# A change to a kernel

A Trainium2 kernel in Tile. Each change is traced through the code before it is run; then its result is given, and at the end why.

## The inputs

From the reference program:

~~~python
D_MODEL = 1024
BATCH = 1
SEQ = 1024
DEPTH = 1
ATTN_HEADS = 4
HEAD_DIM = 64
V_HEAD_DIM = 2 * HEAD_DIM
ATTN_WIDTH = ATTN_HEADS * V_HEAD_DIM
QK_WIDTH = ATTN_HEADS * 2 * HEAD_DIM
ROT_DIM = HEAD_DIM // 4
ROPE_THETA = 500000.0
Q_BLOCK = 128
LAMBDA_INIT_SCALE = 0.1
SSM_WIDTH = D_MODEL // 2
SSM_GROUP = 16
SSM_GROUPS = SSM_WIDTH // SSM_GROUP
SSM_STATE = 64
DT_MIN = 1e-3
DT_MAX = 1e-1
EPS = 1e-6
IN_SIZES = (QK_WIDTH, QK_WIDTH, ATTN_WIDTH, ATTN_WIDTH, SSM_WIDTH, SSM_WIDTH, D_MODEL, D_MODEL)
IN_WIDTH = sum(IN_SIZES)
IN_OFFSETS = tuple(int(o) for o in np.cumsum(IN_SIZES)[:-1])
kernel_name = "hybrid_diffattn_s5_encoder_block"
~~~

The reference program's inputs, by name, type and shape:

~~~text
x: float32 [1, 1024, 1024]
c: float32 [1, 1024]
positions: int32 [1, 1024]
w_ada: float32 [1, 1024, 3072]
b_ada: float32 [1, 3072]
g_pre: float32 [1, 1024]
w_in: float32 [1, 1024, 5120]
lam_qk: float32 [1, 4, 64]
g_subln: float32 [1, 128]
ssm_lam_re: float32 [1, 2, 32, 64]
ssm_lam_im: float32 [1, 2, 32, 64]
ssm_log_dt: float32 [1, 2, 32]
ssm_b_re: float32 [1, 2, 32, 64, 16]
ssm_b_im: float32 [1, 2, 32, 64, 16]
ssm_c_re: float32 [1, 2, 32, 16, 64]
ssm_c_im: float32 [1, 2, 32, 16, 64]
ssm_d: float32 [1, 512]
w_glu: float32 [1, 512, 512]
b_glu: float32 [1, 512]
w_up_attn: float32 [1, 512, 1024]
w_up_ssm: float32 [1, 512, 1024]
w_out: float32 [1, 1024, 1024]
g_final: float32 [1024]
~~~

## The kernel

This version passes the check below. Parts that the changes do not touch are left out, as marked.

~~~python
import math
from collections import deque
from contextlib import ExitStack
import concourse.bass as bass
import concourse.tile as tile
from concourse import mybir
from concourse._compat import with_exitstack
F32 = mybir.dt.float32
F32R = mybir.dt.float32r
I32 = mybir.dt.int32
AF = mybir.ActivationFunctionType
ALU = mybir.AluOpType
AX = mybir.AxisListType
PSUM = bass.MemoryType.PSUM
DRAM = bass.MemoryType.DRAM
P = 128
D = 1024
S = 1024
KD = D // P
T = 8
# ... lines 21 to 30 left out
START = (
    "q0 i q1 a0 q2 v0 s0 q3 s1 t00 a1 g0 q4 t01 e00V g1 v1 t10 e01A t11 g2 q5 s2 s3 w4 t20 a2 e10A v2 t21 "
    "e11A t30 s4 q6 t31 s5 t40 e20A e31V e21A t41 c0 p0 q7 c0 c0 c0 a3 t50 c0 d4 e30A v3 k0 e40A t51 e41A "
    "s6 p1 e50A x0 e51A c1 c1 h00 c1 t60 H0 c1 d5 t61 e60V k1 H1 s7 m0000 x1 e61A t70 L0 W3 h10 t71 X "
# ... lines 35 to 62 left out
):
    nc = tc.nc
    V, A, G, PE, SP = nc.vector, nc.scalar, nc.gpsimd, nc.tensor, nc.sync
    def tt(o, a, b, op, e=None):
        (e or V).tensor_tensor(out=o, in0=a, in1=b, op=op)
    def mul(o, a, b, e=None):
        tt(o, a, b, ALU.mult, e)
    def add(o, a, b, e=None):
# ... lines 71 to 73 left out
    def ts(o, a, s1, s2, op0, op1=None, e=None):
        if op1 is None:
# ... lines 76 to 78 left out
    def stt(o, a, s, b, op0, op1):
        V.scalar_tensor_tensor(out=o, in0=a, scalar=s, in1=b, op0=op0, op1=op1)
    def act(o, i, f, **kw):
        A.activation(out=o, in_=i, func=f, **kw)
    def f32(ap):
        return ap.bitcast(F32)
    def split(hi, lo, src, lo_eng=None):
        act(hi, src, AF.Copy)
        sub(lo, src, f32(hi), lo_eng)
    pp = ctx.enter_context(tc.tile_pool(name="pp", bufs=1, side="left"))
    ps_mm = ctx.enter_context(tc.tile_pool(name="ps_mm", bufs=2, space=PSUM, side="left"))
    dr = ctx.enter_context(tc.tile_pool(name="dr", bufs=1, space=DRAM))
    cst = pp.tile([P, C_W], F32, name="cst")
    ident = cst[:, C_ID:C_ID + P]
    ones = pp.tile([P, 1], F32, name="ones")
    cols = pp.tile([P, 48], F32, name="cols")
    lamc = pp.tile([P, 1], F32, name="lamc")
    silc = pp.tile([P, KD], F32, name="silc")
    CC, CG, CB, CBG, CSUB = 0, 8, 16, 40, 44
# ... lines 98 to 103 left out
    ofd = dr.tile([4, P, S], F32, name="ofd")
    gad = dr.tile([8, P, S], F32, name="gad")
    zad = dr.tile([4, P, S], F32, name="zad")
# ... lines 107 to 114 left out
    for b in range(4):
        plan.append((w0, OU + b * P, 8))
    for b in range(4):
        plan.append((w0, OZS + b * P, 8))
    for b in range(4):
        plan.append((w0, OZA + b * P, 8))
    for m in range(8):
        plan.append((w0, OGS + m * P, 8))
    for m in range(GA1):
        plan.append((w0, OGA + m * P, 8))
    for n in range(2):
        plan.append((w_glu[0], n * 2 * P, 4))
    for m in range(4):
        plan.append((w_up_ssm[0], m * 2 * P, 4))
    for o in (OQ, OK, OV):
        plan.append((w0, o, 8))
    for h in range(1, 4):
        for o in (OQ, OK, OV):
            plan.append((w0, o + h * P, 8))
    for m in range(GA1, 8):
        plan.append((w0, OGA + m * P, 8))
    for m in range(4):
        plan.append((w_up_attn[0], m * 2 * P, 4))
    w_state = {"load": 0, "split": 0, "get": 0, "eng": V}
    w_raw, w_hl = {}, {}
    def w_load(t=None):
# ... lines 141 to 145 left out
        if t is None:
            t = pp.tile([P, 8 * P], F32, tag="wr", bufs=2, name="wr")
        SP.dma_start(out=t[:].rearrange("p (k n) -> p k n", k=k), in_=src[:, c0:c0 + n].rearrange("(k p) n -> p k n", p=P))
        w_raw[i] = t
        w_state["load"] += 1
    def w_split():
        i = w_state["split"]
# ... lines 153 to 155 left out
        h = pp.tile([P, 8 * P], F32R, tag="wh", bufs=2, name="wh")
        l = pp.tile([P, 8 * P], F32R, tag="wl", bufs=2, name="wl")
        split(h, l, r, w_state["eng"])
        k = plan[i][2]
        w_hl[i] = tuple(t[:].rearrange("p (k n) -> p k n", k=k) for t in (h, l))
        w_state["split"] += 1
    def w_get(c0=None):
        i = w_state["get"]
        assert c0 is None or plan[i][1] == c0, (i, plan[i][1], c0)
        while w_state["load"] <= i:
            w_load()
        while w_state["split"] <= i:
# ... lines 168 to 170 left out
    def w_ahead():
        i = w_state["get"]
        while w_state["split"] <= min(i, len(plan) - 1):
            while w_state["load"] <= w_state["split"]:
# ... lines 175 to 180 left out
        for hf in range(2):
            ps = (pool or ps_mm).tile([P, 512], F32, tag="mm", name="mm")
# ... lines 183 to 196 left out
    def run_all(g):
        for _ in g:
            pass
    def drive(main, fill):
        budget = 0.0
        for q in main:
            budget += q or 0.1
            while budget > 0:
                w = next(fill, None)
                if w is None:
# ... lines 207 to 212 left out
    def rr_merge(*gs):
        gs = list(gs)
        while gs:
            for g in list(gs):
                if next(g, gs) is gs:
# ... lines 218 to 220 left out
    def rsqrt_gen(pool, ss, n, scale, tg, res):
# ... lines 222 to 225 left out
        res.append(y)
        ts(v, ss, scale, EPS, ALU.mult, ALU.add)
# ... lines 228 to 232 left out
        for _ in range(3):
            mul(t, y, y)
            yield
            stt(t, t, -0.5, v, ALU.mult, ALU.mult)
            yield
            stt(y, t, 1.5, y, ALU.add, ALU.mult)
            yield
    def exp_precise(pool, dst, src, n, tg="ex"):
# ... lines 241 to 251 left out
        stt(r, k, -LN2HI, xc, ALU.mult, ALU.add)
        yield
        stt(r, k, -LN2LO, r, ALU.mult, ALU.add)
# ... lines 255 to 258 left out
        for n, q in enumerate((720, 120, 24, 6, 2, 1)):
            stt(p, p, 1.0 / q, r, ALU.add, ALU.mult)
# ... lines 261 to 269 left out
    def sincos(pool, s, co, th, n):
# ... lines 271 to 274 left out
        for sh in (16, 6, 0):
# ... lines 276 to 280 left out
            for pc in (p1, p2, p3):
                stt(r, k, -pc, src, ALU.mult, ALU.add)
# ... lines 283 to 293 left out
        for q1, q2 in ((-5040, -40320), (120, 720), (-6, -24)):
            stt(s, s, 1.0 / q1, w, ALU.add, ALU.mult)
            stt(co, co, 1.0 / q2, w, ALU.add, ALU.mult)
            yield
        stt(s, s, 1.0, r, ALU.add, ALU.mult)
        stt(co, co, 0.5, w, ALU.add, ALU.mult)
        yield
        for _ in range(2):
            ts(k, co, -1.0, 1.0, ALU.mult, ALU.add)
            stt(co, s, 2.0, s, ALU.mult, ALU.mult)
            yield
            stt(s, s, 2.0, k, ALU.mult, ALU.mult)
# ... lines 306 to 315 left out
    def limit(g, n):
        for _ in range(n):
            if next(g, g) is g:
                return
            yield
    def bc(ap, axis, shape):
        return ap.unsqueeze(axis).to_broadcast(shape)
    def startup():
# ... lines 324 to 326 left out
        xq = tc.alloc_tile_pool(name="xq", bufs=1, side="right")
# ... lines 328 to 342 left out
        def load_x(t):
            xt.append(xq.tile([P, D], F32, tag="x", bufs=T, name="x"))
            SP.dma_start(out=xt[t], in_=xv[t])
        def load_wa(k):
# ... lines 347 to 349 left out
            for a in range(2):
                SP.dma_start(out=w[:, :, a], in_=wav[:, :, a * D + k * P:a * D + k * P + P])
        SP.dma_start(out=cst, in_=cst_in)
# ... lines 353 to 359 left out
        A.dma_start(out=rows[CSUB:CSUB + 1, :], in_=g_subln)
# ... lines 361 to 373 left out
        for q in range(4):
            G.dma_start(out=dd[32 * q:32 * q + 32], in_=dv[q].partition_broadcast(32))
        G.dma_start(out=lq, in_=lam_qk[0].partition_broadcast(P))
# ... lines 377 to 389 left out
            V.tensor_copy(out=pr, in_=pr_.pop("ps")[:, 0:96].rearrange("p (a g) -> p a g", a=3))
# ... lines 391 to 411 left out
        def csq(o_r, o_i, i_r, i_i, t):
            mul(t, i_i, i_i)
            mul(o_r, i_r, i_r)
            stt(o_i, i_r, 2.0, i_i, ALU.mult, ALU.mult)
# ... lines 416 to 430 left out
        def seed(tab, m):
            G.memset(tab[:, 0, 0], 1.0)
            G.memset(tab[:, 1, 0], 0.0)
# ... lines 434 to 437 left out
        def params_b():
            mag, sn, co, lr, li, den = (small[k] for k in ("mag", "sn", "co", "lr", "li", "den"))
            are, aim = sb("are"), sb("aim")
# ... lines 441 to 473 left out
            def e_pow():
                cur = (co, sn)
                t0 = sb("et0")
                for q in range(8):
# ... lines 478 to 480 left out
                    if q >= 2:
                        es.append(nxt)
                    if q == 1:
                        half.append(nxt)
# ... lines 485 to 491 left out
            for _ in rr_merge(coef(), w_tab(), e_pow(), r8_gen()):
# ... lines 493 to 516 left out
            for _ in rr_merge(r_tab(tb), h_tab(tc_), f_gen()):
# ... lines 518 to 520 left out
            mul(dd, dd, bc(cst[:, C_EYE:C_EYE + 16], 1, [P, 8, 16]), G)
            yield
        def put_tabs():
# ... lines 524 to 526 left out
            act(wt[0:64], small["wn"][0:64], AF.Copy)
            act(wt[64:P], small["wn"][64:P, :, ::-1, :], AF.Copy)
            yield 4.0
            for dst, nm in ((rb, "rbn"), (ra, "ran")):
                src = small[nm]
                act(dst[:, 0], src[:, 0], AF.Copy)
                act(dst[0:64, 1], src[0:64, 1], AF.Copy)
                act(dst[64:P, 1], src[64:P, 1], AF.Copy, scale=-1.0)
                yield 0.1
            tabs.update(wt=wt, rb=rb, ra=ra)
        def lam_gen():
# ... lines 538 to 543 left out
            V.tensor_reduce(out=ls, in_=lp, axis=AX.X, op=ALU.add)
# ... lines 545 to 552 left out
        def params_c():
            s2 = s2p[0]
            bn = [s2.tile([32, 2, 1024], F32, tag="bn", bufs=2, name="bn") for _ in range(2)]
            cn = [s2.tile([P, 4, 2, 64], F32, tag="cn", bufs=2, name="cn") for _ in range(2)]
            for i, (bsrc, csrc) in enumerate(((b_re, c_re), (b_im, c_im))):
                SP.dma_start(out=bn[i], in_=bsrc[0].rearrange("d g p h -> g d (p h)"))
                for d in range(2):
                    SP.dma_start(out=cn[i][:, :, d, :], in_=csrc[0, d].rearrange("(t g) h p -> (g h) t p", t=4))
# ... lines 561 to 563 left out
            G.memset(bz, 0.0)
            yield 4.0
            for i in range(2):
# ... lines 567 to 570 left out
                act(bs[:, i], ps[:].rearrange("p (h g) -> p h g", h=16), AF.Copy)
# ... lines 572 to 575 left out
                act(bc_[:, i, :, :, 1], ps[:].rearrange("p (g h) -> p g h", h=16), AF.Copy)
# ... lines 577 to 579 left out
        def params_d():
# ... lines 581 to 591 left out
            for i in range(2):
                for d in range(2):
                    act(bz[64 * d:64 * d + 64, i, :, d, :], bb[64 * d:64 * d + 64, i].rearrange("p h g -> p g h"), AF.Copy,
                        scale=1.0 - 2.0 * i)
# ... lines 596 to 600 left out
        def acc(k):
# ... lines 602 to 607 left out
            else:
                stt(a, w[:, kk], silc[:, kk:kk + 1], a, ALU.mult, ALU.add)
# ... lines 610 to 620 left out
        def h_sc(k):
            ps = hps.pop(k)
            sc = st.tile([P, 2], F32, tag="sc", bufs=3, name="sc")
            b = cols[:, CB + k:CB + k + 9:8]
# ... lines 625 to 629 left out
            ts(sc[:, 1:2], ps[:, 3:4], b[:, 1:2], cols[:, CG + k:CG + k + 1], ALU.add, ALU.mult)
# ... lines 631 to 633 left out
        ss = xq.tile([P, 8], F32, name="ss")
        def sq(t):
            act(junk, xt[t], AF.Square, accum_out=ss[:, t:t + 1])
# ... lines 637 to 639 left out
        def rs_act(sl):
            act(rs[:, sl], ss[:, sl], AF.Sqrt, scale=1.0 / D, bias=eps[:, 0:1])
        def rs_vec(sl):
            y, v, t = rs[:, sl], rv[:, sl], rt[:, sl]
            ts(v, ss[:, sl], 1.0 / D, EPS, ALU.mult, ALU.add)
# ... lines 645 to 648 left out
            stt(t, t, -0.5, v, ALU.mult, ALU.mult)
            yield
            stt(y, t, 1.5, y, ALU.add, ALU.mult)
# ... lines 652 to 654 left out
        def scale(t):
            ts(xt[t], xt[t], rs[:, t:t + 1], None, ALU.mult)
        def turn(t, k4):
# ... lines 658 to 661 left out
                ps = ps_mm.tile([P, 512], F32, tag="mm", name="mm")
# ... lines 663 to 665 left out
        def ev(t, k4, e):
            o, i = xnT[:, k4 * 4:k4 * 4 + 4, t * P:t * P + P], pss.pop((t, k4))[:].rearrange("p (k j) -> p k j", k=4)
            if e is V:
                V.tensor_copy(out=o, in_=i)
            else:
                act(o, i, AF.Copy)
        def w_tile(i, part):
            if i == 2:
                return st.tile([P, 8 * P], F32R, tag="w2" + part, bufs=1, name="w2" + part)
            return pp.tile([P, 8 * P], F32R, tag="w" + part, bufs=2, name="w" + part)
        def w_hi(i):
            wu[i] = [w_tile(i, "h")]
            act(wu[i][0], w_raw[i], AF.Copy)
        def w_lo(i):
            wu[i].append(w_tile(i, "l"))
            sub(wu[i][1], w_raw.pop(i), f32(wu[i][0]))
            if i < 3:
                w_state["split"] = w_state["get"] = max(i + 1, w_state["get"])
            else:
                w_hl[i] = tuple(t[:].rearrange("p (k n) -> p k n", k=8) for t in wu[i])
                w_state["split"] = i + 1
        hid = {}
        def h_hi(k, hf):
# ... lines 689 to 692 left out
            act(hid["hh"][:, k, sl], xnT[:, k, sl], AF.Identity, scale=s[:, 1:2], bias=s[:, 0:1])
# ... lines 694 to 697 left out
        def h_full(k):
            s = hsc.pop(k)
            act(xnT[:, k, :], xnT[:, k, :], AF.Identity, scale=s[:, 1:2], bias=s[:, 0:1])
        def h_lo(k):
            sub(hid["hl"][:, k, :], xnT[:, k, :], f32(hid["hh"][:, k, :]))
        def warm(n):
            ps = last["tp"]
            for _ in range(n):
# ... lines 706 to 713 left out
                upd[b, hf] = ps_mm.tile([P, 512], F32, tag="mm", name="mm") if b == 0 else psx.tile([P, 512], F32, tag="u4", bufs=4, name="u4")
            left[b, hf] -= 1
            PE.matmul(out=upd[b, hf], lhsT=w[:, k, :], rhs=hid[r][:, k, hf * 512:hf * 512 + 512], start=first, stop=(left[b, hf] == 0))
        ps = tp()
        PE.transpose(ps[:, 0:45], rows, ident[0:45, 0:45])
        V.tensor_copy(out=cols[:, 0:45], in_=ps[:, 0:45])
        sgc = pq.tile([P, KD], F32, name="sgc")
        ts(sgc, cols[:, CC:CC + 8], -1.0, None, ALU.mult)
        ts(cols[:, CB + 8:CB + 16], cols[:, CB + 8:CB + 16], 1.0, None, ALU.add)
        ts(cols[:, CSUB:CSUB + 1], cols[:, CSUB:CSUB + 1], 1.0 - LAM_INIT, None, ALU.mult)
        def silu_c():
            run_all(exp_precise(pq, sgc, sgc, KD, "sx"))
            ts(sgc, sgc, 1.0, None, ALU.add)
            V.reciprocal(out=sgc, in_=sgc)
            mul(silc, cols[:, CC:CC + 8], sgc)
        RG = [slice(0, 2), slice(2, 4), slice(4, 6), slice(6, 8)]
        ENG = {"V": V, "A": A}
        steps = {
            "q": sq, "i": silu_c, "a": lambda g: rs_act(RG[g]), "v": lambda g: run_all(rs_vec(RG[g])), "s": scale, "t": turn,
            "e": lambda t, k4, e: ev(t, k4, ENG[e]), "H": w_hi, "L": w_lo, "p": h_pe, "c": acc, "k": h_k, "x": h_sc, "h": h_hi,
            "f": h_full, "l": h_lo, "m": mm, "w": warm, "d": load_wa, "X": x_done, "W": lambda i: w_load(),
# ... lines 735 to 737 left out
        for s in START.split():
# ... lines 739 to 743 left out
        def u_evac(b):
            t = pp.tile([P, S], F32, tag="stg", bufs=2, name="uT")
            def f(hf, sl, ps):
                tv = t[:].rearrange("p (t j) -> p t j", t=T)[:, 4 - 4 * hf:8 - 4 * hf]
                act(tv[:, ::-1], ps[:].rearrange("p (t j) -> p t j", t=4), AF.Copy)
                if hf == 1:
                    SP.dma_start(out=ud[b * P:b * P + P, :], in_=t)
# ... lines 751 to 756 left out
        def rest():
            w_state["eng"] = V
            sp2.append(tc.alloc_tile_pool(name="sp2", bufs=1, side="right"))
            s2p.append(tc.alloc_tile_pool(name="s2", bufs=1, side="right"))
            pc = params_c()
            yield next(pc)
# ... lines 763 to 768 left out
    def side_angles(rq):
        pi = rq.tile([P, T], I32, name="pi")
        pf = rq.tile([P, T], F32, name="pf")
        SP.dma_start(out=pi, in_=positions[0].rearrange("(j t) -> j t", t=T))
        yield
        V.tensor_copy(out=pf, in_=pi)
        yield
        an = rq.tile([P, T, 8], F32, name="an")
        mul(an, bc(pf[:], 2, [P, T, 8]), bc(cst[:, C_FREQ:C_FREQ + 8], 1, [P, T, 8]))
        sn = rq.tile([P, T * 8], F32, name="sn")
        co = rq.tile([P, T * 8], F32, name="co")
        yield from sincos(rq, sn, co, an[:].rearrange("p t f -> p (t f)"), T * 8)
        rt.update(co=co, sn=sn)
    def ssm_main(t, ye):
        yo = tc.alloc_tile_pool(name="yo", bufs=1, side="right")
        hb = tc.alloc_tile_pool(name="hb", bufs=1, side="right")
        psw = tc.alloc_tile_pool(name="ps_ssm", bufs=1, space=PSUM, side="right")
        wt, rb, ra, bct, bz, dd, r8 = (t[k] for k in ("wt", "rb", "ra", "bc", "bz", "dd", "r8"))
        st_ = {}
        def outer(o_r, o_i, br, bi, wr, wi, tmp):
            mul(o_r, br, wr)
            mul(tmp, bi, wi)
            sub(o_r, o_r, tmp)
            mul(o_i, bi, wr)
            mul(tmp, br, wi)
            add(o_i, o_i, tmp)
        def stage_a(i):
            g = slice(4 * i, 4 * i + 4)
            cb = hb.tile([P, 2, 4, 8, 16, 2], F32, tag="cb", bufs=3, name="cb")
            tv = hb.tile([P, 4, 8, 32], F32, tag="t1", bufs=1, name="tv")
            sc = [P, 4, 8, 32]
            bv = [bc(bct[:, q, g].rearrange("p g h x -> p g (h x)"), 2, sc) for q in range(2)]
            wv = [bc(wt[:, q, :, g].rearrange("p k g -> p g k"), 3, sc) for q in range(2)]
            cf = cb[:].rearrange("p q g t h x -> p q g t (h x)")
            outer(cf[:, 0], cf[:, 1], bv[0], bv[1], wv[0], wv[1], tv)
            st_[i] = dict(cb=cb)
        def stage_rot(i):
            g = slice(4 * i, 4 * i + 4)
            rr = hb.tile([P, 2, 4, 8, 16], F32, tag="rr", bufs=2, name="rr")
            tv = hb.tile([P, 4, 8, 32], F32, tag="t1", bufs=1, name="tv")
            sr = [P, 4, 4, 16]
            rv = [bc(ra[:, q, :, g].rearrange("p k g -> p g k"), 3, sr) for q in range(2)]
            rw = [bc(rb[:, q, :, g].rearrange("p k g -> p g k"), 2, sr) for q in range(2)]
            outer(rr[:, 0, :, 4:8], rr[:, 1, :, 4:8], rv[0], rv[1], rw[0], rw[1], tv[:, :, 0:4, 0:16])
            st_[i]["rr"] = rr
        def stage_r(i):
            d = st_[i]
            rr = d["rr"]
            rt = hb.tile([P, 4, P], F32, tag="rt", bufs=2, name="rt")
            act(rt, bc(r8[:, 4 * i:4 * i + 4], 2, [P, 4, P]), AF.Copy)
            G.memset(rt[0:64, :, 0:1], 0.0)
            G.memset(rt[64:P, :, P - 1:P], 0.0)
            for q in range(2):
                f = rr[:, q].rearrange("p g a b -> p g (a b)")
                act(f[:, :, 0:64][:, :, ::-1], f[:, :, 64:P], AF.Copy, scale=1.0 - 2.0 * q)
            d["rt"] = rt
        def stage_u(i):
            ut = hb.tile([P, 4, P], F32, tag="ut", bufs=2, name="ut")
            for q in range(4):
                r0 = (4 * i + q) * 16
                SP.dma_start(out=ut[:, q, :], in_=ud[r0:r0 + 16, :].rearrange("h (t j) -> t h j", t=T))
            st_[i]["ut"] = ut
        def stage_b(i):
            d = st_[i]
            cb = d["cb"]
            gt = hb.tile([P, 2, 4, P], F32, tag="gt", bufs=1, name="gt")
            for q in range(2):
                ps = psw.tile([P, 512], F32, tag="tp", bufs=2, name="tp")
                for c4 in range(4):
                    PE.transpose(ps[:, c4 * P:c4 * P + P], cb[:, q, c4, :, :, 0].rearrange("p t h -> p (t h)"), ident)
                act(gt[:, q], ps[:].rearrange("p (c q) -> p c q", c=4), AF.Copy)
            d.update(gt=gt)
        def stage_k(i):
            d = st_[i]
            cb = d["cb"]
            kp = psw.tile([P, P], F32, tag="k", bufs=1, name="kp")
            for c4 in range(4):
                for q in range(2):
                    PE.matmul(out=kp[32 * c4:32 * c4 + 32, :],
                              lhsT=bz[:, q, 4 * i + c4].rearrange("p d h -> p (d h)"),
# ... lines 849 to 856 stand in the diff
            m = hb.tile([P, 4, P], F32, tag="m", bufs=2, name="m")
            for c4 in range(4):
                src = kd[i, 32 * c4:32 * c4 + 16, :]
                SP.dma_start(out=m[:, c4, :], in_=toeplitz(src))
            d.update(m=m)
        def toeplitz(src):
            a = src.unsqueeze(0).to_broadcast([8, 16, 240])
            ap = [list(q) for q in a.ap]
            ap[0] = [16, 8]
            ap[2] = [1, P]
            return bass.AP(tensor=src.tensor, offset=src.offset, ap=ap)
        def stage_c(i):
            d = st_[i]
            gt, ut, rr = d["gt"], d["ut"], d["rr"]
            wp = [psw.tile([P, 4, P], F32, tag="w", bufs=2, name="w") for _ in range(2)]
            for q in range(2):
                for c4 in range(4):
                    PE.matmul(out=wp[q][:, c4, :], lhsT=gt[:, q, c4, :], rhs=ut[:, c4, :], start=True, stop=True)
            rre = rr[:, 0].rearrange("p g a b -> p g (a b)")
            rim = rr[:, 1].rearrange("p g a b -> p g (a b)")
            wv = hb.tile([P, 2, 4, P], F32, tag="wv", bufs=1, name="wv")
            t1 = hb.tile([P, 4, P], F32, tag="t1", bufs=1, name="t1")
            mul(wv[:, 0], wp[0], rre)
            mul(t1, wp[1], rim)
            add(wv[:, 0], wv[:, 0], t1)
            mul(wv[:, 1], wp[0], rim)
            mul(t1, wp[1], rre)
            sub(wv[:, 1], wv[:, 1], t1)
            d.update(wv=wv, rre=rre, rim=rim)
        def stage_s(i):
            d = st_[i]
            wv, rt = d["wv"], d["rt"]
            sb = hb.tile([P, 2, 514], F32, tag="sb", bufs=1, name="sb")
            rf = rt[:].rearrange("p g j -> p (g j)")
            for q in range(2):
                wf = wv[:, q].rearrange("p g j -> p (g j)")
                V.tensor_tensor_scan(out=sb[0:64, q, 2:514], data0=rf[0:64], data1=wf[0:64],
                                     initial=0.0, op0=ALU.mult, op1=ALU.add)
                V.tensor_tensor_scan(out=sb[64:P, q, 0:512][:, ::-1], data0=rf[64:P, ::-1], data1=wf[64:P, ::-1],
                                     initial=0.0, op0=ALU.mult, op1=ALU.add)
            sv = sb[:, :, 1:513].rearrange("p q (g j) -> p q g j", g=4)
            V.memset(sv[0:64, :, :, 0:1], 0.0)
            V.memset(sv[64:P, :, :, P - 1:P], 0.0)
            d.update(sv=sv)
        def stage_d(i):
            d = st_.pop(i)
            sv, rre, rim = (d[k] for k in ("sv", "rre", "rim"))
            z = hb.tile([P, 2, 4, P], F32, tag="z", bufs=1, name="z")
            t1 = hb.tile([P, 4, P], F32, tag="t1", bufs=1, name="t1")
            mul(z[:, 0], sv[:, 0], rre)
            mul(t1, sv[:, 1], rim)
            add(z[:, 0], z[:, 0], t1)
            mul(z[:, 1], sv[:, 1], rre)
            mul(t1, sv[:, 0], rim)
            sub(z[:, 1], z[:, 1], t1)
            return d, z
        def stage_e(i, d, z):
            ut, cb, m = d["ut"], d["cb"], d["m"]
            yp = psw.tile([P, 4, P], F32, tag="y", bufs=1, name="yp")
            for c4 in range(4):
                PE.matmul(out=yp[:, c4, :], lhsT=m[:, c4, :], rhs=ut[:, c4, :], start=True, stop=False)
                for q in range(2):
                    PE.matmul(out=yp[:, c4, :], lhsT=cb[:, q, c4, :, :, 1].rearrange("p t h -> p (t h)"),
                              rhs=z[:, q, c4, :], start=False, stop=(q == 1))
            ys = yo.tile([P, 4, P], F32, tag="ys", bufs=2, name="ys")
            act(ys, yp, AF.Copy if i < NH - 1 else AF.Gelu_apprx_tanh)
            for c4 in range(4):
                r0 = (4 * i + c4) * 16
                SP.dma_start(out=yd[r0:r0 + 16, :].rearrange("h (t j) -> t h j", t=T), in_=ys[:, c4, :])
        NH = 8
        w_state["eng"] = V
        ang = side_angles(yep)
        next(ang)
        stage_a(0)
        stage_rot(0)
        stage_u(0)
        yield 8.0
        stage_r(0)
        stage_b(0)
        stage_a(1)
# ... lines 937 to 943 left out
        for i in range(NH):
# ... lines 945 to 958 left out
            if prev is not None:
                stage_e(*prev)
            if i in (3, 5, 7):
                SP.dma_start(out=ye[:, (i - 3) // 2], in_=yd[(i - 3) // 2 * P:(i - 1) // 2 * P, :])
# ... lines 963 to 967 left out
        w_state["eng"] = G
        run_all(ang)
# ... lines 970 to 976 left out
    def side_evac(dst, m, func):
        t = pp.tile([P, S], F32, tag="stg", bufs=2, name="side")
        scale = 0.5 if func == AF.Tanh else 1.0
        def f(hf, sl, ps):
            act(t[:, sl], ps, func, scale=scale)
            if hf == 1:
                SP.dma_start(out=dst[m], in_=t)
# ... lines 984 to 988 left out
    s1_fill = chain(unit(OU + 3 * P, 8, hh, hl, u_evac(3)), lazy_units([(OZS + b * P, zsd, b, AF.Silu) for b in range(4)]
                         + [(OZA + b * P, zad, b, AF.Silu) for b in range(4)]
# ... lines 991 to 999 left out
    def side_prep(rq, ps2):
        xs = rq.tile([P, 2, T, 2, 64], F32, name="xs")
        G.memset(xs[:, 0], 1.0)
        G.memset(xs[:, 1], 0.0)
        wg = {}
        def load_wg(kk):
            if kk < KD:
                wg[kk] = rq.tile([P, D], F32, tag="wg", bufs=4, name="wg")
                SP.dma_start(out=wg[kk], in_=w_ada[0, kk * P:kk * P + P, 2 * D:3 * D])
        bg = rq.tile([1, D], F32, name="bg")
        SP.dma_start(out=bg, in_=b_ada[0, 2 * D:3 * D].unsqueeze(0))
# ... lines 1011 to 1032 left out
        for kk in range(KD):
# ... lines 1034 to 1036 left out
            else:
                stt(acc, w, silc[:, kk:kk + 1], acc, ALU.mult, ALU.add)
            load_wg(kk + 4)
            for _ in range(SB):
                yield
        add(acc[0:1, :], acc[0:1, :], bg)
        for _ in range(SC):
            yield
        gr = rq.tile([1, D], F32, name="gr")
        for hf in range(2):
            ps = ps2.tile([1, 512], F32, tag="tp", bufs=2, name="gp")
            PE.matmul(out=ps, lhsT=ones, rhs=acc[:, hf * 512:hf * 512 + 512], start=True, stop=True)
            act(gr[:, hf * 512:hf * 512 + 512], ps, AF.Copy, scale=0.5)
            yield
        SP.dma_start(out=gd, in_=gr)
    SB, SC = 4, 4
    def s2_main():
# ... lines 1054 to 1058 left out
        def load_g(m):
            if m < 8:
                gts[m] = yp.tile([P, S], F32, tag="gt", bufs=3, name="gt")
                SP.dma_start(out=gts[m], in_=gsd[m])
        yq = tc.alloc_tile_pool(name="yq", bufs=1, side="right")
# ... lines 1064 to 1066 left out
        def load_z(n):
            if n < 4:
                zts[n] = yq.tile([P, S], F32, tag="zt", bufs=2, name="zt")
                SP.dma_start(out=zts[n], in_=zsd[n])
                mul(zts[n], zts[n], ye[:, n] if n < 3 else t, G)
        co = yp.tile([P, T * 8], F32, name="cos")
        sn = yp.tile([P, T * 8], F32, name="sin")
        G.tensor_copy(out=co, in_=rt["co"])
        G.tensor_copy(out=sn, in_=rt["sn"])
        rt.update(co=co, sn=sn)
        t = yq.tile([P, S], F32, name="yt")
        for r in range(2):
            SP.dma_start(out=t[64 * r:64 * r + 64], in_=yd[3 * P + 64 * r:3 * P + 64 * r + 64, :])
# ... lines 1080 to 1084 left out
        for b in range(3):
            split(yh[:, b], yl[:, b], ye[:, b])
            yield 1.5
        act(t[0:64], t[0:64], AF.Gelu_apprx_tanh)
        split(yh[:, 3], yl[:, 3], t)
        w_state["eng"] = V
        yield 1000.0
        def glu_ev(n):
            def ev(hf, sl, ps):
                zt = zts[n]
                sg = yq.tile([P, 512], F32, tag="sg", bufs=2, name="sg")
                act(sg, ps, AF.Sigmoid, bias=cols[:, CBG + n:CBG + n + 1])
                mul(sg, sg, zt[:, sl])
                split(y2h[:, n, sl], y2l[:, n, sl], sg)
# ... lines 1099 to 1113 left out
        def up_ev(m):
            def ev(hf, sl, ps):
                gt = gts[m]
                if hf == 0:
                    pts[m] = yg.tile([P, S], F32, tag="pt", bufs=2, name="pt")
                stt(pts[m][:, sl], gt[:, sl], 1.0, ps, ALU.add, ALU.mult)
# ... lines 1120 to 1123 left out
        w_state["eng"] = G
        for m in range(0, 8, 2):
            for q in unit_pair(m * P, y2h, y2l, [up_ev(m), up_ev(m + 1)]):
                next(prep, None)
                yield q
        run_all(prep)
# ... lines 1130 to 1134 left out
    po = tc.alloc_tile_pool(name="po", bufs=1, side="right")
    p3 = tc.alloc_tile_pool(name="p3", bufs=1, side="right")
    ps3 = tc.alloc_tile_pool(name="ps_3", bufs=1, space=PSUM, side="right")
    heads = {}
# ... lines 1139 to 1143 left out
        while pend:
            pop()
    def skip():
        pass
    def with_pend(g, every):
        for n, q in enumerate(g):
            if q is not None and n % every == 0:
                pop()
            yield q
    def rope_unit(c0, scale, h, finish):
        t = {}
        def ev(hf, sl, ps):
            if hf == 0:
                t["q"] = p3.tile([P, S], F32R, tag="ta", bufs=2, name="rq")
            tq = t["q"]
            lo = tq
            q = f32(tq[:, sl])
            e = V if h == 0 else G
            act(q, ps, AF.Copy, scale=scale)
            def turn():
                sh = p3.tile([P, 512], F32, tag="tb", name="rs")
                V.stream_shuffle(out=sh, in_=q, mask=ROPE_SWAP)
                mul(sh, sh, sinT[:, sl], e)
                mul(q, q, cosT[:, sl], e)
                add(q, q, sh, e)
            def cut():
                if hf == 0:
                    t["h"] = p3.tile([P, S], F32R, tag="tc", name="rh")
                hi = t["h"]
                act(hi[:, sl], q, AF.Copy)
                sub(lo[:, sl], q, f32(hi[:, sl]), e)
            pend.extend([turn, skip, skip, cut])
            if hf == 1:
                pend.append(lambda: finish(t["h"], lo))
        yield from unit(c0, 8, hh, hl, ev)
    def prep_q(h):
        qq = p3.tile([P, 2, S], F32R, tag="qq", bufs=2, name="qq")
        heads.setdefault(h, {})["qq"] = qq
        def finish(hi, lo):
            SP.dma_start(out=f32(qq[0:64, 0]), in_=f32(hi[0:64]))
            SP.dma_start(out=f32(qq[64:P, 0]), in_=f32(lo[0:64]))
            SP.dma_start(out=f32(qq[0:64, 1]), in_=f32(hi[64:P]))
            SP.dma_start(out=f32(qq[64:P, 1]), in_=f32(lo[64:P]))
            heads[h]["q_done"] = True
            if h == 0:
                turn_q(0)
        yield from rope_unit(OQ + h * P, 0.125, h, finish)
    def prep_k(h):
        kk = p3.tile([P, 2, S], F32R, tag="kk", bufs=2, name="kk")
        heads[h].update(kk=kk)
        def finish(hi, lo):
            for cc in range(2):
                for r, t in enumerate((hi, lo)):
                    SP.dma_start(out=f32(kk[64 * r:64 * r + 64, cc]), in_=f32(t[64 * cc:64 * cc + 64]))
        yield from rope_unit(OK + h * P, 1.0, h, finish)
    qb_t = {}
    def turn_q(p):
        h, q = divmod(p, 4)
        if h > 3:
            return
        qq = heads[h]["qq"]
        assert heads[h].get("q_done")
        qb_t[p] = qb = p3.tile([P, 2, 256], F32R, tag="qb", bufs=2, name="qb")
        tok = slice(q * 256, q * 256 + 256)
        for r in range(2):
            SP.dma_start(out=f32(qb[64 * r:64 * r + 64]), in_=f32(qq[64 - 64 * r:P - 64 * r, :, tok]))
    def prep_v(h):
        vt = p3.tile([P, S], F32, tag="tv", name="vt")
        heads[h]["vt"] = vt
        def ev(hf, sl, ps):
            act(vt[:, sl], ps, AF.Copy)
        yield from unit(OV + h * P, 8, hh, hl, ev)
    def make_v(h):
        vt = heads[h].pop("vt")
        vh = p3.tile([P, 8, P], F32R, tag="vh", name="vh")
        vl = p3.tile([P, 8, P], F32R, tag="vl", name="vl")
        for hf in range(2):
            ps = ps3.tile([P, 4, P], F32, tag="tp", bufs=2, name="tp")
            for k in range(4):
                PE.transpose(ps[:, k, :], vt[:, (hf * 4 + k) * P:(hf * 4 + k + 1) * P], ident)
# ... lines 1224 to 1231 stand in the diff
            yield from prep_k(h)
            yield from prep_v(h)
        yield from lazy_units([(OGA + m * P, gad, m, AF.Tanh) for m in range(GA1, 8)])
    e_t, wt_t = {}, {}
    def qk(g):
        h, i = divmod(g, 8)
        H = heads[h]
        if i == 0:
            flush()
            H["zr"] = po.tile([P, 8, 2], F32, tag="zr", bufs=2, name="zr")
        tok = slice(i * P, i * P + P)
        tb = slice(i % 2 * P, i % 2 * P + P)
        nm = p3.tile([P, 2], F32, tag="nm", bufs=2, name="nm")
        zz = p3.tile([P, 2], F32, tag="zz", bufs=2, name="zz")
        es = []
        for cc in range(2):
            sc = ps3.tile([P, S], F32, tag="sc", bufs=2, name="sc")
            for hf in range(2):
                sl = slice(hf * 512, hf * 512 + 512)
                PE.matmul(out=sc[:, sl], lhsT=H["qq"][:, cc, tok], rhs=H["kk"][:, cc, sl], start=True, stop=False)
                PE.matmul(out=sc[:, sl], lhsT=qb_t[g // 2][:, cc, tb], rhs=H["kk"][:, cc, sl], start=False, stop=True)
            V.tensor_reduce(out=nm[:, cc:cc + 1], in_=sc, axis=AX.X, op=ALU.max, negate=True)
            e = p3.tile([P, S], F32, tag="e", bufs=3, name="e")
            act(e, sc, AF.Exp, bias=nm[:, cc:cc + 1], accum_out=zz[:, cc:cc + 1])
            es.append(e)
        e_t[g] = (es, zz)
        if g % 2 == 0:
            turn_q(g // 2 + 1)
    def mix(g):
        h, i = divmod(g, 8)
        es, zz = e_t[g]
        r = heads[h]["zr"][:, i]
        w = p3.tile([P, 1], F32, tag="wm", bufs=2, name="wm")
        V.reciprocal(out=r, in_=zz)
        stt(w, r[:, 1:2], zz[:, 0:1], lamc, ALU.mult, ALU.mult)
        stt(es[0], es[1], w[:, 0:1], es[0], ALU.mult, ALU.add)
        e_t[g] = es[0]
    def transpose_w(g):
        p, s = divmod(g, 2)
        if s == 0:
            wt_t[p] = (p3.tile([P, 8, 256], F32R, tag="wth", name="wth"),
                       p3.tile([P, 8, 256], F32R, tag="wtl", name="wtl"))
        wh, wl = wt_t[p]
        e = e_t.pop(g)
        for hf in range(2):
            ps = ps3.tile([P, 4, P], F32, tag="tp", bufs=2, name="tp")
            for k in range(4):
                kt = hf * 4 + k
                PE.transpose(ps[:, k, :], e[:, kt * P:kt * P + P], ident)
            split(wh[:, hf * 4:hf * 4 + 4, s * P:s * P + P], wl[:, hf * 4:hf * 4 + 4, s * P:s * P + P], ps)
    def pv(p):
        h, q = divmod(p, 4)
        H = heads[h]
        wh, wl = wt_t.pop(p)
        ps = ps_mm.tile([P, 512], F32, tag="mm", name="pv")
        n = 0
        for kt in range(8):
            for a, r in ((H["vh"], wh), (H["vh"], wl), (H["vl"], wh)):
# ... lines 1290 to 1314 stand in the diff
        rs = res[0]
        mul(rs, rs, zr[:, :, 0])
        yield
# ... lines 1318 to 1334 stand in the diff
        flush()
        make_v(0)
        NG = 32
        gens = {}
        def spot(s, g):
            h, i = divmod(g, 8)
            if g < 8:
                return
            if (i, s) == EV["v"] and h < 4:
# ... lines 1344 to 1349 stand in the diff
                next(gens[h])
            if (i, s) == EV["norm"]:
                run_all(gens[h])
            if (i, s) == EV["back"]:
                of = o_back(h - 1)
                SP.dma_start(out=ofd[h - 1], in_=of)
        for g in range(NG + 2):
            fa, fb = (FA, FB) if g < 24 else (LA, LB)
            if g < NG:
                qk(g)
            spot(0, g)
            yield fa
            spot(1, g)
            if g >= 3 and g % 2 == 1:
                pv((g - 3) // 2)
            if 1 <= g <= NG:
                transpose_w(g - 1)
            if g < NG:
                mix(g)
            spot(2, g)
            yield fb / 2
            spot(3, g)
# ... lines 1372 to 1378 stand in the diff
    p2.release()
    op = tc.alloc_tile_pool(name="op", bufs=1, side="right")
    oh = op.tile([P, 4, S], F32R, name="oh")
    ol = op.tile([P, 4, S], F32R, name="ol")
    sgs, pts = {}, {}
    def load_m(m):
        if m < 8:
            sgs[m] = op.tile([P, S], F32, tag="sg", bufs=3, name="sga")
            SP.dma_start(out=sgs[m], in_=gad[m])
# ... lines 1388 to 1403 stand in the diff
    drive(s3_tail(), fill3)
    ps3.release()
    hpq[1].release()
    hpq[0].release()
    mp = tc.alloc_tile_pool(name="mp", bufs=1, side="left")
    ps4 = tc.alloc_tile_pool(name="ps_4", bufs=1, space=PSUM, side="right")
    mh = mp.tile([P, 8, S], F32R, name="mh")
    ml = mp.tile([P, 8, S], F32R, name="ml")
    wq = tc.alloc_tile_pool(name="wq", bufs=1, side="left")
    class Pool4:
        @staticmethod
        def tile(*a, **k):
            k["tag"] = "m4"
            return ps4.tile(*a, bufs=6, **k)
    wv = w_out[0].rearrange("(k p) n -> p k n", p=P)
    ov = out[0].rearrange("(j t) d -> t j d", t=T)
    xv = x[0].rearrange("(j t) d -> t j d", t=T)
    wo = []
    def load_wo(hf, pool):
        woh = pool.tile([P, 8, 512], F32R, name="woh")
        wol = pool.tile([P, 8, 512], F32R, name="wol")
        wo.append((woh, wol))
        raws = {}
        def load(j):
            if j < 4:
                raws[j] = wq.tile([P, 8 * P], F32, tag="wor", bufs=2, name="wor")
                SP.dma_start(out=raws[j][:].rearrange("p (k n) -> p k n", k=2),
                             in_=wv[:, 2 * j:2 * j + 2, hf * 512:hf * 512 + 512])
        load(0)
        load(1)
        for j in range(4):
            yield
            split(woh[:, 2 * j:2 * j + 2].rearrange("p k n -> p (k n)"),
                  wol[:, 2 * j:2 * j + 2].rearrange("p k n -> p (k n)"), raws[j])
            load(j + 2)
    wgen = load_wo(0, wq)
    late = []
    def merge_late():
        if late:
            m, sl = late.pop(0)
            split(mh[:, m, sl], ml[:, m, sl], pts[m][:, sl])
            if sl.start > 0:
                load_m(m + 3)
    def merge_ev(m):
        def ev(hf, sl, ps):
            sg, pt = sgs[m], pts[m]
            stt(sg[:, sl], sg[:, sl], 1.0, ps, ALU.add, ALU.mult)
            add(pt[:, sl], pt[:, sl], sg[:, sl], G if m < 7 else V)
            merge_late()
            late.append((m, sl))
        return ev
    for m in range(3):
        load_m(m)
    w_state["eng"] = V
    for m in range(0, 8, 2):
        for n, _ in enumerate(unit_pair(m * P, oh, ol, [merge_ev(m), merge_ev(m + 1)], Pool4)):
            if m == 0 and n == 12 or m in (2, 4) and n in (2, 10):
                next(wgen, None)
    merge_late()
    run_all(wgen)
    op.release()
    po.release()
    fp = tc.alloc_tile_pool(name="fp", bufs=1, side="right")
    xr = []
    for t in range(T):
        a = fp.tile([P, D], F32, tag="xr", bufs=T, name="xr")
        SP.dma_start(out=a, in_=xv[t])
        xr.append(a)
        if t == 0:
            gate = pp.tile([P, D], F32, tag="wh", bufs=2, name="gate")
            SP.dma_start(out=gate, in_=gd[0].partition_broadcast(P))
            wgen = load_wo(1, fp)
            next(wgen)
    gf = pp.tile([P, D], F32, tag="wl", bufs=2, name="gf")
    SP.dma_start(out=gf, in_=g_final.partition_broadcast(P))
    sq = fp.tile([P, T, 3], F32, name="sq")
    cc = fp.tile([P, T], F32, name="cc")
    xg = pp.tile([P, D], F32, tag="wh", bufs=2, name="xg")
    def part(t, sl, ps, j, mid=None):
        x_t = xr[t][:, sl]
# ... lines 1484 to 1489 left out
        jk = pp.tile([P, D], F32, tag="stg", bufs=2, name="jk")
        act(jk[:, 0:n], x_t, AF.Square, accum_out=sq[:, t, j:j + 1])
    def cut(t, hf, lo, n):
        ps = Pool4.tile([P, 512], F32, name="op")
# ... lines 1494 to 1501 left out
    def inv(t, j):
# ... lines 1503 to 1505 left out
        act(y, sq[:, t, j:j + 1], AF.Sqrt, scale=1.0 / D, bias=cc[:, t:t + 1])
        stt(v, sq[:, t, j:j + 1], 1.0 / D, cc[:, t:t + 1], ALU.mult, ALU.add)
        V.reciprocal(out=y, in_=y)
        mul(u, y, y)
        stt(u, u, -0.5, v, ALU.mult, ALU.mult)
        stt(y, u, 1.5, y, ALU.add, ALU.mult)
        return y[:, 0:1]
    def finish(t, rs):
        stt(xr[t], xr[t], rs, gf, ALU.mult, ALU.mult)
        SP.dma_start(out=ov[t], in_=xr[t])
    for t in range(T):
        part(t, slice(0, 512), cut(t, 0, 0, 512), 0)
        next(wgen, None)
        ts(cc[:, t:t + 1], sq[:, t, 0:1], 1.0 / D, EPS, ALU.mult, ALU.add)
# ... lines 1520 to 1525 left out
    mul(xg[:, 0:512], xr[t][:, 0:512], gf[:, 0:512], G)
    part(t, slice(512, 768), cut(t, 1, 0, 256), 1)
    finish(T - 2, rs)
    part(t, slice(768, D), cut(t, 1, 256, 256), 2,
         lambda: stt(cc[:, t:t + 1], sq[:, t, 1:2], 1.0 / D, cc[:, t:t + 1], ALU.mult, ALU.add))
    mul(xg[:, 512:D], xr[t][:, 512:D], gf[:, 512:D], G)
    rs = inv(t, 2)
    act(xg[:, 0:512], xg[:, 0:512], AF.Copy, scale=rs)
    SP.dma_start(out=ov[t][:, 0:512], in_=xg[:, 0:512])
# ... lines 1535 to 1551 left out
def kernel(**inputs):
# ... lines 1553 to 1560 left out
    for name, a in named:
        arrays[f"in_{name}_dram"] = a
        args.append(nc.dram_tensor(f"in_{name}_dram", a.shape, _mybir.dt.from_np(a.dtype), kind="ExternalInput").ap())
    args.append(nc.dram_tensor("out_0_dram", (1, S, D), F32, kind="ExternalOutput").ap())
# ... lines 1565 to 1569 left out
~~~

## The check

Each version is built for the chip and then run in the instruction-level simulator with its race detector on. The run must end, and the outputs must be finite and agree with the reference within bounds. A version can fail by a data race, a semaphore race, a deadlock, NaN or inf, wrong values, a read of memory that it has not written, or a refusal by the build. The simulator fills memory that was never written with NaN and refuses most reads of bytes that still belong to an earlier tile. Tile gives a tile its slot at its first write; tiles of one tag take their slots in the order in which the code first writes them, while other ready work may be reordered; a deadlock over slots is found when the kernel is built.

## Change 1, to the kernel above

~~~diff
--- before.py
+++ after.py
@@ -849,8 +849,8 @@
                               rhs=cb[:, q, c4, :, :, 1].rearrange("p t h -> p (t h)"), start=(q == 0), stop=(q == 1),
                               tile_position=(0, 32 * c4))
             kf = hb.tile([P, 240], F32, tag="kf", bufs=1, name="kf")
+            act(kf[:, P:240], kp[:, 16:P], AF.Copy)
             V.stream_shuffle(out=kf[:, 0:P], in_=kp, mask=SWAP16)
-            act(kf[:, P:240], kp[:, 16:P], AF.Copy)
             add(kf[:, 112:P], kf[:, 112:P], kp[:, 0:16])
             add(kf[:, 112:P], kf[:, 112:P], dd[:, i])
             SP.dma_start(out=kd[i], in_=kf)
@@ -1224,8 +1224,8 @@
             split(vh[:, hf * 4:hf * 4 + 4], vl[:, hf * 4:hf * 4 + 4], ps)
         heads[h].update(vh=vh, vl=vl)
     def load_za(h):
-        heads[h]["sz"] = po.tile([P, S], F32, tag="sz", name="sz")
-        SP.dma_start(out=heads[h]["sz"], in_=zad[h])
+        heads[h]["of"] = pp.tile([P, S], F32, tag="stg", bufs=2, name="of")
+        SP.dma_start(out=heads[h]["of"], in_=zad[h])
     def s3_fill():
         for h in range(1, 4):
             yield from prep_q(h)
@@ -1290,25 +1290,34 @@
                 PE.matmul(out=ps[:, 0:256], lhsT=a[:, kt, :], rhs=r[:, kt, :], start=(n == 0), stop=(n == 23))
                 n += 1
         if q == 0:
-            H["o"] = po.tile([P, S], F32, tag="o", name="o")
+            H["o"] = po.tile([P, S], F32, tag="o", bufs=2, name="o")
         act(H["o"][:, q * 256:q * 256 + 256], ps[:, 0:256], AF.Copy)
     def o_turn(h):
         H = heads[h]
         o = H["o"]
-        H["on"] = on = pp.tile([P, 8, P], F32, tag="stg", bufs=2, name="on")
+        H["on"] = on = o[:].rearrange("p (t e) -> p t e", t=8)
         for hf in range(2):
             ps = ps3.tile([P, 4, P], F32, tag="tp", bufs=2, name="tp")
             for k in range(4):
                 PE.transpose(ps[:, k, :], o[:, (hf * 4 + k) * P:(hf * 4 + k + 1) * P], ident)
             act(on[:, hf * 4:hf * 4 + 4], ps, AF.Copy)
-    def o_norm(h, e=G):
+    def o_norm(h, e=G, big=None):
         H = heads[h]
         on, zr = H["on"], H["zr"]
         ss = po.tile([P, 8], F32, tag="oss", name="oss")
-        for t in range(8):
-            jk = po.tile([P, P], F32, tag="jk", name="jk")
-            act(jk, on[:, t], AF.Square, scale=zr[:, t, 0:1], accum_out=ss[:, t:t + 1])
-        yield
+        if big is None:
+            for t in range(8):
+                jk = po.tile([P, P], F32, tag="jk", name="jk")
+                act(jk, on[:, t], AF.Square, scale=zr[:, t, 0:1], accum_out=ss[:, t:t + 1])
+            yield
+        else:
+            z2 = po.tile([P, 8], F32, tag="jk", name="z2")
+            for hf in range(2):
+                act(big[:, hf * 512:hf * 512 + 512], H["o"][:, hf * 512:hf * 512 + 512], AF.Square)
+            yield
+            mul(z2, zr[:, :, 0], zr[:, :, 0])
+            V.tensor_reduce(out=ss, in_=big[:].rearrange("p (t e) -> p t e", t=8), axis=AX.X, op=ALU.add)
+            mul(ss, ss, z2)
         res = []
         for _ in rsqrt_gen(po, ss, 8, 1.0 / P, "o", res):
             yield
@@ -1318,17 +1327,16 @@
         mul(on, on, bc(rs[:], 2, [P, 8, P]), e)
     def o_back(h):
         H = heads.pop(h)
-        on, sz = H["on"], H["sz"]
+        on, of = H["on"], H["of"]
         pss = []
         for hf in range(2):
             ps = ps3.tile([P, 512], F32, tag="tp", bufs=2, name="tp")
             for k in range(4):
                 PE.transpose(ps[:, k * P:k * P + P], on[:, hf * 4 + k, :], ident)
             pss.append(ps)
-        of = pp.tile([P, S], F32, tag="stg", bufs=2, name="of")
         for hf, ps in enumerate(pss):
             sl = slice(hf * 512, hf * 512 + 512)
-            stt(of[:, sl], ps, cols[:, CSUB:CSUB + 1], sz[:, sl], ALU.mult, ALU.mult)
+            stt(of[:, sl], ps, cols[:, CSUB:CSUB + 1], of[:, sl], ALU.mult, ALU.mult)
         return of
     def s3_main():
         run_all(with_pend(chain(prep_q(0), prep_k(0), prep_v(0)), 1))
@@ -1344,6 +1352,7 @@
                 make_v(h)
             if (i, s) == EV["turn"]:
                 o_turn(h - 1)
+            if (i, s) == EV["za"]:
                 load_za(h - 1)
             if (i, s) == EV["sq"]:
                 gens[h] = o_norm(h - 1)
@@ -1372,7 +1381,7 @@
             yield fb / 2
     FA, FB = 2.0, 2.1
     LA, LB = 1.7, 1.75
-    EV = {"v": (1, 3), "turn": (2, 3), "sq": (3, 3), "norm": (4, 0), "back": (5, 3)}
+    EV = {"v": (1, 3), "turn": (2, 3), "sq": (3, 3), "norm": (4, 0), "za": (5, 0), "back": (5, 3)}
     fill3 = with_pend(s3_fill(), 2)
     drive(s3_main(), fill3)
     p3.release()
@@ -1388,16 +1397,19 @@
             pts[m] = op.tile([P, S], F32, tag="pt", bufs=3, name="pta")
             SP.dma_start(out=pts[m], in_=pad[m])
     def s3_tail():
-        for h in range(3):
-            t = op.tile([P, S], F32, tag="sg", bufs=3, name="ofl")
-            SP.dma_start(out=t, in_=ofd[h])
-            split(oh[:, h], ol[:, h], t)
         o_turn(3)
         load_za(3)
+        norm = o_norm(3, V, op.tile([P, S], F32, tag="pt", bufs=3, name="sq2"))
+        next(norm)
+        ofl = []
+        for h in range(3):
+            ofl.append(op.tile([P, S], F32, tag="sg", bufs=3, name="ofl"))
+            SP.dma_start(out=ofl[h], in_=ofd[h])
         yield 3.0
-        for _ in o_norm(3, V):
-            pass
-        yield 12.0
+        run_all(norm)
+        for h in range(3):
+            split(oh[:, h], ol[:, h], ofl[h])
+            yield 3.0
         of = o_back(3)
         split(oh[:, 3], ol[:, 3], of)
         yield 1000.0
~~~

### Trace

1. Hunks in order.
   - `stage_k`: the `act` into `kf[:, P:240]` now precedes the `stream_shuffle` into `kf[:, 0:P]`. Both read PSUM tile `kp`.
   - `load_za`: po tag `sz` is gone. `zad[h]` now lands in a pp `stg` tile kept as `heads[h]["of"]`.
   - `pv`: tag `o` gets `bufs=2`.
   - `o_turn`: `on` becomes a view of `o` instead of a `stg` tile.
   - `o_norm`: new path with `big`; `z2` [P,8] shares tag `jk`.
   - `o_back`: `of` is multiplied in place and no longer allocated there.
   - `s3_main`/`EV`: `load_za` moves from (2,3) to (5,0).
   - `s3_tail`: `o_turn(3)` and `load_za(3)` now come first, `sq2` is taken from op tag `pt`, the `ofd` loads come later, and the splits move after the norm.

2. `stage_k`. `kp[:, 16:P]` has 112 columns and `kf[:, P:240]` has 112. The shuffle covers columns 0..127. The ranges are disjoint, so the swap changes no value. The following `add(kf[:, 112:P], kf[:, 112:P], kp[:, 0:16])` needs only the shuffle, which is still before it on VectorE.
   Is there a collision on the bank of `kp`? The Trainium skill's PSUM page says that ScalarE and VectorE on one bank and quadrant at once raise an error, reads against reads included. Tile orders any same-bank pair of two engines within a tensor, so the shuffle now waits for the copy.
   `kf` has one slot, whose previous user ends with `SP.dma_start(out=kd[i], in_=kf)`. The `act`, now first writer, waits for that; the shuffle comes behind the `act` through the bank order. No race.

3. Space. In po, one `sz` slot of 1024×4 = 4096 B goes and one more `o` slot of 4096 B comes. `z2` is 32 B in a tag sized by `jk` at 512 B. `sq2` is [P, S] F32, equal to a `pt` slot. `stg` keeps two 4 KiB slots. Net growth is zero.

4. In-place `o_turn`. For hf=0, the four transposes read `o[:, 0:512]` into one `ps`; then `act(on[:, 0:4], ps)` writes view blocks 0..3, which are the same columns 0:512. For hf=1, reads and write are both 512:1024. Does the hf=0 write destroy anything hf=1 needs? No, the halves do not meet. Within a half, the copy takes `ps` as input, so it follows all four transposes by data. Block t of `on` holds columns t·128..t·128+127 of the old `o` on partitions, as before.

5. Lifetime of `o`. `pv(p)` runs at g = 2p+3, so head h's first write is at g = 8h+3 and its last quarter at g = 8h+9.
   - Head 0: written at g=3..9, `o_turn(0)` at g=10 (slot 3), `o_back` at g=13.
   - Head 1's `o` is first written at g=11, while head 0's still lives: two slots are needed, and `bufs=2` gives them.
   - Head 2's at g=19 needs head 0's slot, released by the `o_back` at g=13.
   - Head 3's at g=27 needs head 1's, released by the back at g=21.
   No tile waits on something written later than itself. With one slot the view would have blocked; the `bufs=2` line closes it.

6. `of` at (5,0). For head 0: `spot(0,13)` calls `load_za(0)`, and `spot(3,13)` calls `o_back(0)`. The key `of` is set before `H["of"]` is read. The same holds at g=21 and g=29. For h=4 the loop ends at g=33, where i=1, so the tail does head 3's share itself.
   The tile is wholly written by the DMA from `zad[h]` before `stt(of[:, sl], ps, ..., of[:, sl], ...)`. Input and output patterns are identical and element by element, so the in-place form is sound; one PSUM input and one SBUF input is legal on VectorE. The multiply gives ps·col·sz, the old value.

7. Can the `stg` slots deadlock? Users in this phase are `of` and the `side` tiles of the fill units. Formerly `on` held a slot from (2,3) to (5,3), and `of` took the other at the end. Now one `of` is held from (5,0) to (5,3), about 4 units of fill budget (`FA + FB`), or less for `LA`, `LB`. A `side` tile takes the other slot and frees it by its own `SP.dma_start(out=dst[m], in_=t)`.
   Does releasing `of` need a later `stg` tile? `o_back` needs `on`, tag `tp` and `of` only, and allocates no `stg` any more. Slots come from a free pool, so another `side` can reuse the slot the previous one frees. No cycle appears. The lines of `lazy_units` are left out.

8. `o_norm` with `big`. The old path gave sum((on·zr)²). The new one squares `H["o"]`, which after `o_turn(3)` is the transposed data, since `on` views it. `big` viewed "p (t e)" with t=8 matches `on`. The reduce over X gives [P,8], then `mul(ss, ss, z2)` with z2 = zr². As zr is constant along e, the sums agree up to rounding. Range: `e` is at most 1 after max subtraction, so sums over 1024 keys and their squares stay far below fp32 overflow for ordinary v.
   Both halves of `big` are written before the reduce; `z2` and `ss` are written before they are read. `jk` and `oss` have earlier users in head 2's norm, finished at g=28. The `mul(z2, ...)` and the reduce are consecutive on VectorE; that engine's page warns that a read after a write there is not safe without a semaphore, and Tile emits the semaphores from the tracked dependencies for `mul(ss, ss, z2)`.

9. Tail order. `next(norm)` stops at the first `yield` after the two Square activations. `op` is allocated before `s3_tail` is driven. Tag `pt`: `sq2` takes one slot of three; `load_m(0)`, `load_m(1)` take two, and `load_m(2)` needs `sq2` freed, whose last reader is the reduce in `run_all(norm)`, long before. Tag `sg`: three `ofl` tiles fill three slots, freed by the three splits, before `load_m(0..2)` in program order. `ofd[2]` was written at g=29, and `ofl[2]` reads it through a tracked DRAM pool tile.
   `of` of head 3 holds one `stg` slot over 3.0 + 9.0 of fill; by step 7 the other suffices. After `o_back(3)` the last split reads `of`, then `yield 1000.0` drains the fill. `oh`/`ol` blocks 0..2 and 3 are all written before `unit_pair`.

10. Operands of the view: `mul(on, on, bc(rs[:], 2, [P, 8, P]), e)` on SBUF is legal on GpSimd and VectorE; `on[:, hf * 4 + k, :]` is [P,128] for the transpose. No printed line still reads `H["sz"]`.

11. Weighing. No fault was found. The riskiest new access is the in-place `act(on[:, hf * 4:hf * 4 + 4], ps, AF.Copy)` over `o`, closed by the copy depending on all four transposes through `ps` and by `bufs=2` on `o`. Next is the longer hold of `of` in `stg`, closed by `o_back` needing no further `stg` tile. The forecast is a pass; the remaining doubt lies in slot order with left-out fill code.

Verdict before the run: it passes the check (chance of passing: 88 in 100).

### Result

The version passed the check. It also gave the right result on a Trainium2 chip.

## Why change 1 passed

A near version deadlocked:

~~~text
DeadlockException: Deadlock detected!
Tile o_4990 (needed by I-4991, InstActivation from kernel.py::82) is waiting for a slot of tag 'o' (without tag= or offset=, a tile's tag is its name) of pool 'po' (bufs=1); all of that tag's slots are held by o_4320.
Tile mm_5014 (needed by I-5015, InstMatmult from kernel.py::187) is waiting for a slot of tag 'mm' (without tag= or offset=, a tile's tag is its name) of pool 'ps_mm' (bufs=2); all of that tag's slots are held by mm_4876, pv_4965.
If the tiles on a line above must be live at the same time, raise bufs= for their tag or give some of them another tag.
  line 1572, in kernel: with _tile.TileContext(nc) as tc:
~~~

From that version to this one (the hunks that bear on the fault; 6 others are left out):

~~~diff
--- before.py
+++ after.py
@@ -1291,10 +1291,10 @@
                 n += 1
         if q == 0:
-            H["o"] = po.tile([P, S], F32, tag="o", name="o")
+            H["o"] = po.tile([P, S], F32, tag="o", bufs=2, name="o")
         act(H["o"][:, q * 256:q * 256 + 256], ps[:, 0:256], AF.Copy)
     def o_turn(h):
         H = heads[h]
         o = H["o"]
-        H["on"] = on = pp.tile([P, 8, P], F32, tag="stg", bufs=2, name="on")
+        H["on"] = on = o[:].rearrange("p (t e) -> p t e", t=8)
         for hf in range(2):
             ps = ps3.tile([P, 4, P], F32, tag="tp", bufs=2, name="tp")
@@ -1302,16 +1302,21 @@
                 PE.transpose(ps[:, k, :], o[:, (hf * 4 + k) * P:(hf * 4 + k + 1) * P], ident)
             act(on[:, hf * 4:hf * 4 + 4], ps, AF.Copy)
-    def o_norm(h, e=G):
+    def o_norm(h, e=G, big=None):
         H = heads[h]
         on, zr = H["on"], H["zr"]
         ss = po.tile([P, 8], F32, tag="oss", name="oss")
-        z2 = po.tile([P, 8], F32, tag="jk", name="z2")
-        act(H["o"], on[:].rearrange("p t e -> p (t e)"), AF.Square)
-        yield
-        mul(z2, zr[:, :, 0], zr[:, :, 0])
-        V.tensor_reduce(out=ss, in_=H["o"][:].rearrange("p (t e) -> p t e", t=8), axis=AX.X, op=ALU.add)
-        yield
-        mul(ss, ss, z2)
-        yield
+        if big is None:
+            for t in range(8):
+                jk = po.tile([P, P], F32, tag="jk", name="jk")
+                act(jk, on[:, t], AF.Square, scale=zr[:, t, 0:1], accum_out=ss[:, t:t + 1])
+            yield
+        else:
+            z2 = po.tile([P, 8], F32, tag="jk", name="z2")
+            for hf in range(2):
+                act(big[:, hf * 512:hf * 512 + 512], H["o"][:, hf * 512:hf * 512 + 512], AF.Square)
+            yield
+            mul(z2, zr[:, :, 0], zr[:, :, 0])
+            V.tensor_reduce(out=ss, in_=big[:].rearrange("p (t e) -> p t e", t=8), axis=AX.X, op=ALU.add)
+            mul(ss, ss, z2)
         res = []
         for _ in rsqrt_gen(po, ss, 8, 1.0 / P, "o", res):
~~~

The riskiest point is the lifetime of `o`. `pv(p)` runs at g = 2p+3, so head 1's `o` is first written at g=11, between `spot(1, g)` and `spot(2, g)`. In the new version `on` is a view of head 0's `o`, which therefore lives from g=3 until `o_back` at g=13. Two `o` tiles overlap, and `bufs=2` gives each a slot. Head 2's first write, at g=19, comes after head 0's release, and head 3's, at g=27, after head 1's at g=21.

The near version kept `on` in `stg` but used the old `o` as scratch: `act(H["o"], ...)` runs, with `EV["sq"]` at (3, 3) as in both printed kernels, at `spot(3, 11)`, after `pv` has asked for the next `o`, and the reduce reads it later still. With one slot, the activation that first writes the new `o` waits for accesses that the code writes after it. The message fits this: `o_4990`, needed by activation I-4991, waits on `o_4320` with `bufs=1`. The pile-up of `mm_5014` behind `pv_4965` is likely a consequence, since that PSUM tile awaits the blocked copy.

The deciding rule comes from the message and the stated slot order: a tile needs another slot if, with the order kept as written, it is still used behind its successor's first write on the same engine, or by work that depends on that write, unless that late use is moved. In the kernel before the change, the last use of `o` was `o_turn` at g=10, so one slot sufficed.

The trace in hindsight. Step 5 decided it: it computed the first writes at g=3, 11, 19 and 27, the releases at g=13 and 21, and said one slot would have blocked. Recounted, these hold. Step 7 is false in "about 4 units of fill budget (`FA + FB`)": from `spot(0, g)` to `spot(3, g)` the yields are `fa` and one `fb / 2`, so 3.05, or 2.575 with `LA`, `LB`. Its conclusion stands, as the hold is shorter. Step 7 also rested on the left-out `lazy_units`; the pass settles the doubt about `stg` slots in the build, and the chip run gave the right result.

To carry over. When a change makes a later stage use an existing tile as a view or as scratch, find the loop trip where the next tile of that tag is first written and compare it with the old tile's new last use; if they overlap, and a late use depends on that first write or is queued behind it on the same engine, let `bufs` cover both, or move the late use or give it another tile.
